# Kernel tail: the last 512 output columns of the last token tile go through TensorE and ScalarE, and the final chunk's waits are rearranged

A Trainium2 kernel in raw Bass, reviewed for correctness before it was run.

## The reference

~~~python
import jax, jax.numpy as jnp
from jax import lax
import numpy as np
D_MODEL = 2048
BATCH = 1
SEQ = 512
DEPTH = 1
CHUNK = 64
W_A = D_MODEL // 2
W_B = D_MODEL // 2
D_MIX = W_A + W_B
H_A = 8
D_K = W_A // H_A
D_V = W_A // H_A
CONV_WIDTH = 31
N_IN = 4 * W_A + 3 * W_B
EPS = 1e-6
LB_FLOOR = 1e-30
kernel_name = "hgrn2_conformer_hybrid_trunk"
def rmsnorm(x, g):
    xf = x.astype(jnp.float32)
    y = xf * lax.rsqrt(jnp.mean(xf * xf, axis=-1, keepdims=True) + EPS)
    return (y * g.astype(jnp.float32)).astype(x.dtype)
def layernorm(x, g, b):
    xf = x.astype(jnp.float32)
    mu = jnp.mean(xf, axis=-1, keepdims=True)
    var = jnp.mean(jnp.square(xf - mu), axis=-1, keepdims=True)
    y = (xf - mu) * lax.rsqrt(var + EPS)
    return (y * g.astype(jnp.float32) + b.astype(jnp.float32)).astype(x.dtype)
def layer_lower_bounds(lb_logits):
    p = jax.nn.softmax(lb_logits.astype(jnp.float32), axis=0)
    return jnp.cumsum(p, axis=0) - p[0:1]
def hgrn2_mixer(q, fz, iv, lb, norm_g):
    B, T, _ = q.shape
    nc = T // CHUNK
    def heads(u, d):
        return u.astype(jnp.float32).reshape(B, nc, CHUNK, H_A, d).transpose(1, 0, 3, 2, 4)
    lb_h = lb.astype(jnp.float32).reshape(H_A, 1, D_K)
    zq = heads(q, D_K) * (D_K ** -0.5)
    zf = heads(fz, D_K)
    v = heads(iv, D_V)
    log_lb = jnp.log(jnp.maximum(lb_h, LB_FLOOR))
    log_f = jnp.logaddexp(log_lb, jnp.log1p(-lb_h) + jax.nn.log_sigmoid(zf))
    k = (1.0 - lb_h) * jax.nn.sigmoid(-zf)
    causal = jnp.tril(jnp.ones((CHUNK, CHUNK), dtype=bool))[:, :, None]
    def step(S, inp):
        qc, kc, vc, gc = inp
        b = jnp.cumsum(gc, axis=-2)
        diff = b[..., :, None, :] - b[..., None, :, :]
        decay = jnp.where(causal, jnp.exp(jnp.where(causal, diff, 0.0)), 0.0)
        scores = jnp.einsum('bhtk,bhtsk,bhsk->bhts', qc, decay, kc)
        o = jnp.einsum('bhts,bhsv->bhtv', scores, vc) \
            + jnp.einsum('bhtk,bhkv->bhtv', qc * jnp.exp(b), S)
        b_last = b[..., -1:, :]
        S_new = jnp.exp(b_last[..., 0, :])[..., None] * S \
            + jnp.einsum('bhsk,bhsv->bhkv', kc * jnp.exp(b_last - b), vc)
        return S_new, o
    S0 = jnp.zeros((B, H_A, D_K, D_V), jnp.float32)
    _, o = lax.scan(step, S0, (zq, k, v, log_f))
    o = o.transpose(1, 0, 3, 2, 4).reshape(B, T, H_A, D_V)
    o = o * lax.rsqrt(jnp.mean(o * o, axis=-1, keepdims=True) + EPS) * norm_g.astype(jnp.float32)
    return o.reshape(B, T, W_A).astype(q.dtype)
def conformer_conv(u, ug, dw_k, dw_b, ln_g, ln_b):
    a = u * jax.nn.sigmoid(ug)
    y = lax.conv_general_dilated(
        a, dw_k.astype(a.dtype)[:, None, :],
        window_strides=(1,), padding=[(CONV_WIDTH - 1, 0)],
        dimension_numbers=('NWC', 'WIO', 'NWC'), feature_group_count=W_B)
    y = y + dw_b.astype(y.dtype)
    y = layernorm(y, ln_g, ln_b)
    return jax.nn.silu(y)
def setup_inputs(seed: int = 0) -> dict:
    key = jax.random.key(seed)
    ks = jax.random.split(key, 12)
    f32 = jnp.float32
    x = jax.random.normal(ks[0], (BATCH, SEQ, D_MODEL), f32)
    pre_norm_g = 1.0 + 0.05 * jax.random.normal(ks[1], (DEPTH, D_MODEL), f32)
    post_norm_g = 1.0 + 0.05 * jax.random.normal(ks[2], (DEPTH, D_MODEL), f32)
    w_in = jax.random.normal(ks[3], (DEPTH, D_MODEL, N_IN), f32) * D_MODEL ** -0.5
    lb_logits = 0.5 * jax.random.normal(ks[4], (DEPTH, W_A), f32)
    hg_norm_g = 1.0 + 0.05 * jax.random.normal(ks[5], (DEPTH, D_V), f32)
    dw_kernel = jax.random.normal(ks[6], (DEPTH, CONV_WIDTH, W_B), f32) * CONV_WIDTH ** -0.5
    dw_bias = 0.02 * jax.random.normal(ks[7], (DEPTH, W_B), f32)
    conv_ln_g = 1.0 + 0.05 * jax.random.normal(ks[8], (DEPTH, W_B), f32)
    conv_ln_b = 0.02 * jax.random.normal(ks[9], (DEPTH, W_B), f32)
    w_out = jax.random.normal(ks[10], (DEPTH, D_MIX, D_MODEL), f32) * D_MIX ** -0.5
    return {"x": x, "pre_norm_g": pre_norm_g, "post_norm_g": post_norm_g, "w_in": w_in,
            "lb_logits": lb_logits, "hg_norm_g": hg_norm_g, "dw_kernel": dw_kernel,
            "dw_bias": dw_bias, "conv_ln_g": conv_ln_g, "conv_ln_b": conv_ln_b, "w_out": w_out}
def reference(x, pre_norm_g, post_norm_g, w_in, lb_logits, hg_norm_g, dw_kernel,
              dw_bias, conv_ln_g, conv_ln_b, w_out):
    lower_bounds = layer_lower_bounds(lb_logits)
    split_pts = [W_A, 2 * W_A, 3 * W_A, 4 * W_A, 4 * W_A + W_B, 4 * W_A + 2 * W_B]
    for l in range(DEPTH):
        h = rmsnorm(x, pre_norm_g[l])
        proj = jnp.einsum('btd,dn->btn', h, w_in[l].astype(h.dtype))
        q, fz, iv, gate_a, u, ug, gate_b = jnp.split(proj, split_pts, axis=-1)
        o_a = hgrn2_mixer(q, fz, iv, lower_bounds[l], hg_norm_g[l]) * jax.nn.silu(gate_a)
        o_b = conformer_conv(u, ug, dw_kernel[l], dw_bias[l], conv_ln_g[l], conv_ln_b[l]) \
            * jax.nn.silu(gate_b)
        mixed = jnp.concatenate([o_a, o_b], axis=-1)
        y = jnp.einsum('btm,md->btd', mixed, w_out[l].astype(mixed.dtype))
        x = x + rmsnorm(y, post_norm_g[l])
    return x
_drawn_inputs = setup_inputs
def setup_inputs(seed=0):
    import zlib
    import numpy as np
    out = dict(_drawn_inputs(seed))
    spreads = {}
    factors = {'dw_bias': 3.836, 'conv_ln_g': 2.777, 'conv_ln_b': 7.651}
    for name, (base, spread) in spreads.items():
        noise = np.random.default_rng([zlib.crc32(name.encode()), seed]).standard_normal(out[name].shape)
        drawn = base * np.exp(spread * noise) if base else spread * noise
        out[name] = __import__('jax').numpy.asarray(drawn.astype(out[name].dtype))
    for name, factor in factors.items():
        out[name] = (out[name] * factor).astype(out[name].dtype)
    return out
~~~

## The kernel before

This version passed the check below.

Parts that the change does not touch are left out, as marked.

~~~python
from contextlib import ExitStack
import concourse.bass as bass
from concourse import mybir
def build_layer(nc, x, pre_norm_g, post_norm_g, w_in, lb_logits, hg_norm_g, dw_kernel, dw_bias,
                conv_ln_g, conv_ln_b, w_out, out):
    fp32, fp32r, i8 = mybir.dt.float32, mybir.dt.float32r, mybir.dt.int8
    ALU, ACT, AX = mybir.AluOpType, mybir.ActivationFunctionType, mybir.AxisListType
    ds = bass.ds
    P = 128
    _, T, D = x.shape
    W_A = lb_logits.shape[1]
    W_B = dw_bias.shape[1]
    TAPS = dw_kernel.shape[1]
    H = W_A // P
    J = W_B // P
    KT = D // P
    HK = KT // 2
    TT = T // P
    UW = HK * P
    RING = 4
    EPS, LB_FLOOR = 1e-6, 1e-30
    Q_SCALE = float(P) ** -0.5
    LN2_50 = 34.657359027997264
    WARM = 20
    FIRST = (0, 2, 1, 3)
    AHEAD = 2
    HEAD_U = 8
    V_STEPS = [(kind, u) for kind in ("P1", "P2", "P5", "P7", "P6", "P3", "P4") for u in range(KT // 4)]
    UNITS = [("UG", 0, 0), ("UG", 0, 1), ("U", 0, 0), ("U", 0, 1)]
# ... lines 30 to 34 left out
    N_HEAD = len(UNITS)
    UNIT_AT = {unit: n for n, unit in enumerate(UNITS)}
    SUMMED_IN_PLACE = ("P5", "P6", "P4")
    V_LOADS = [n for n, unit in enumerate(UNITS) if unit[1] not in SUMMED_IN_PLACE]
    V_RAW = {n: r for r, n in enumerate(V_LOADS)}
    NO_RAW = N_HEAD - len(V_LOADS)
    N_OUT = N_HEAD + H * HEAD_U
    CHUNKS = D // 512
    OUT_U = (W_A + W_B) // (2 * P)
    N_FAST = N_OUT + OUT_U
    HU = OUT_U // 2
    STEPS = [("P1", u) for u in range(HU)] + [("C", 0)] + [("P2", u) for u in range(HU)] + [("P5", u) for u in range(HU)]
    for at, kind in enumerate(("P6", "P7", "P3", "P4")):
        STEPS += [(kind, 0), (kind, 1), ("C", at + 1), (kind, 2), (kind, 3)]
    LAST_C = [("C", s) for s in range(5, OUT_U)]
    STEPS += LAST_C
    AT = {step: m for m, step in enumerate(STEPS)}
    N_END = N_FAST + len(STEPS)
    COL_C, COL_1, COL_2 = 512, 1024, 1536
    LOADS = [step for step in STEPS if step[0] not in ("P5", "P6", "P4")]
    RAW = {step: q for q, step in enumerate(LOADS)}
# ... lines 56 to 61 left out
    SUM_LANDED = {"P5": 16, "P6": 32, "P4": 48}
    SIDE = {step: i for i, step in enumerate([step for step in STEPS if step[0] in ("P5", "P6", "P7", "P3")])}
    SIDES = 3
    SUM_PARTS = ((0, 4), (4, 2), (6, 2))
    SUM_ORDER = [(n, at) for n in range(4) for at in range(3)]
    M_SUM = {done: at + 1 for at, done in enumerate(SUM_ORDER)}
    JOINED = {"c11": 2, "u2": 4, "u4": 5, "c22": 7, "u3": 9, "c12": 11, "c21": 13}
    SUM_OF = {"P7": 0, "P5": 1, "P6": 2, "P3": 3}
    COL_Q, COL_F, COL_V, COL_GA = 0, W_A, 2 * W_A, 3 * W_A
    COL_U, COL_UG, COL_GB = 4 * W_A, 4 * W_A + W_B, 4 * W_A + 2 * W_B
    HEAD_COLS = (COL_F, COL_Q, COL_GB, COL_GA)
# ... lines 73 to 77 left out
    V_X, OUT_X = ("P1", "P5", "P6", "P4"), ("P1", "P5", "P7", "P4")
    V_LANDED = {"P5": 16, "P6": 32, "P4": 48}
    V_SIDE = {step: i for i, step in enumerate([step for step in V_STEPS if step[0] in ("P5", "P7", "P6", "P3")])}
    S_LANDED = {"P5": 48, "P7": 48, "P6": 80, "P3": 80}
    S_ADDS_AFTER = {6: ("then", "minus", 16), 8: ("first", "minus", 16),
# ... lines 83 to 86 left out
    ADDS_AFTER = {RING + 1: ("P5", KT // 4 - 1)}
# ... lines 88 to 90 left out
    BSUM_AFTER = 6
    V_JOINED = {"P2": 2, "P5": 4, "P7": 8, "P6": 14, "P3": 16, "P4": 18}
    TAPS_AT = {}
# ... lines 94 to 102 left out
    LEVELS = {0: 64, 1: 32, 4: 4}
    MID_K, MID_Q = 2, 3
    WHOLE = 2
    RUN, GROUP = 8, 32
    GROUPS = P // GROUP
    MID_W = [GROUP - RUN * (i + 1) for i in range(3)]
    MID_AT = [GROUPS * sum(MID_W[:i]) for i in range(4)]
    MID = MID_AT[3]
    NEAR = 3 * P // 2
    NEAR_COPIES = 4
    MID_COPIES = 6
    COPIES = NEAR_COPIES + WHOLE + MID_COPIES + 1
    FOUR_MASK, TWO_MASK, NEAR_MASK = MID, MID + P // 2, MID + P
    HALF = T // 2
    PAIRS = [0, 1, 2] + [H // 2 + q for q in range(J // 2)] + [3]
    MIX_AT = [2 * q + r for q in PAIRS for r in range(2)]
    ctx = ExitStack()
    with ctx:
        def sb(name, shape, dt=fp32):
            return ctx.enter_context(nc.sbuf_tensor(name, shape, dt))
        def sems(names):
            return [ctx.enter_context(nc.semaphore(n)) for n in names.split()]
# ... lines 125 to 139 left out
        SQ_U = 6
# ... lines 141 to 143 left out
        PADW = TAPS - 1 + T
# ... lines 145 to 147 left out
        V_SUM = {"P5": v_then, "P7": v_first, "P6": v_then, "P3": v_first}
        v_bsum = [gates[:, 2 * u * T:2 * (u + 1) * T] for u in range(HU)]
        pair_c11, pair_c22 = part(0, 2), part(2, 2)
        bsum = [part(4 + 2 * u, 2) for u in range(HU)]
        pair_c21 = part(16, 2)
        sides = sb("sides", [P, 2 * SIDES * T], fp32r)
        side_hi = [sides[:, 2 * r * T:(2 * r + 1) * T] for r in range(SIDES)]
        side_lo = [sides[:, (2 * r + 1) * T:(2 * r + 2) * T] for r in range(SIDES)]
        y1 = part(12, TT)
        pair_c12 = part(18, 2)
        y0 = gates[:, D:2 * D]
        grow = work[0:KT, 0:P]
        gcol = work[:, T:T + KT]
        stage = work[:, 4 * T:4 * T + 3 * P]
        ident = sb("ident", [P, P])
        ones = sb("ones", [P, P])
        ones_r = sb("ones_r", [P, P], fp32r)
        near = sb("near", [P, 3 * HALF])[:, :]
        near_even, near_odd, near_two = (near[:, n * HALF:(n + 1) * HALF] for n in range(3))
        mask = sb("mask", [P, NEAR_MASK + P], i8)
        NPAR = TAPS + 4
        par = sb("par", [P, NPAR * J + 1])
        par3 = par[:, 0:NPAR * J].rearrange("p (n j) -> p n j", j=J)
        HGC = NPAR * J
        tap = sb("tap", [P, 2 * (TAPS + 1)])
        lnp = sb("lnp", [P, 2])
        lbw = sb("lbw", [P, 4 * H])
        lbp = sb("lbp", [P, 3 * H])
        hcur = sb("hcur", [P, 3])
        ebl = sb("ebl", [P, TT])
        ssq = sb("ssq", [P, TT * CHUNKS])
        rst = sb("rst", [P, 2 * TT])
        epsb = sb("epsb", [P, 1])
        EPSB = epsb[:, 0:1]
        near_mask = mask[:, NEAR_MASK:]
        banks = ctx.enter_context(nc.psum_tensor("banks", [P, 8 * 512], fp32))
        def bank(n, k=1):
            return banks[:, n * 512:(n + k) * 512]
# ... lines 186 to 206 left out
        (hc_ready, f_s, f_v, f_la, key_ready, q_taken) = sems(
            "hc_ready f_s f_v f_la key_ready q_taken")
        (v_turned, v_first_in, v_then_in, v_side_his, v_side_los, v_third, v_kept, v_joined, y_kept) = sems(
            "v_turned v_first_in v_then_in v_side_his v_side_los v_third v_kept v_joined y_kept")
        v_in = sems("v_in0 v_in1 v_in2 v_in3")
        v_added = sems("v_added0 v_added1 v_added2 v_added3")
        (lev_d, lev_e, lev_ready, kdec_e, kdec_ready, qdec_e, qdec_ready, ebl_ready) = sems(
            "lev_d lev_e lev_ready kdec_e kdec_ready qdec_e qdec_ready ebl_ready")
        (lev_done, vals_ready, kt_done, kt_taken, probs_done) = sems(
            "lev_done vals_ready kt_done kt_taken probs_done")
        (st_done, st_v, o_done, osq_done, osq_hi, norm_done, rs_s, on_done, head_done) = sems(
            "st_done st_v o_done osq_done osq_hi norm_done rs_s on_done head_done")
        (mhi_done, mlo_done, y_mm, y_taken, y_sq, y_ssum, y_rs, y_out) = sems(
            "mhi_done mlo_done y_mm y_taken y_sq y_ssum y_rs y_out")
        (first_in0, first_in1, first_in2, first_in3, fast_lo, m_summed, side_his, side_los, kept, joined, gained) = sems(
            "first_in0 first_in1 first_in2 first_in3 fast_lo m_summed side_his side_los kept joined gained")
        third_in = sems("third_in0 third_in1 third_in2 third_in3")
        added = sems("added0 added1 added2 added3")
        first_in = (first_in0, first_in1, first_in2, first_in3)
        block = ctx.enter_context(nc.Block())
        def cut(t, m, odd):
            return t.rearrange("p (g two m) -> p g two m", two=2, m=m)[:, :, odd, :]
        def mid(t, i, blocks=TT):
            t = t.rearrange("p (c x) -> p c x", c=blocks)[:, :, MID_AT[i]:MID_AT[i + 1]]
            return t.rearrange("p c (g w) -> p c g w", g=GROUPS)
        def after(t, i, blocks=TT):
            return t.rearrange("p (c g x) -> p c g x", c=blocks, g=GROUPS)[:, :, :, RUN * (i + 1):]
        def runs(t, m):
            return t.rearrange("p (g m) -> p g m", m=m)
        def every_block(m, blocks=TT):
            return m.rearrange("p (one t) -> p one t", one=1).broadcast_to([P, blocks, m.shape[1]])
        mix_t = mix[:, :].rearrange("p (m t) -> p m t", t=T)
        EARLY, LATE = slice(0, T // 2), slice(T // 2, T)
        def low(i, k, t):
            return mix_t[:, MIX_AT[i]:MIX_AT[i] + k, t]
        def high(i, k, t):
            return mix_t[:, MIX_AT[KT // 2 + i]:MIX_AT[KT // 2 + i] + k, t]
        def side(kind, u):
            return {"P5": low(2 * u, 2, LATE), "P6": high(2 * u, 2, LATE), "P3": high(2 * u, 2, EARLY),
                    "P7": low(2 * u, 2, EARLY)}[kind]
        def y_parts(tt):
            a = slice(tt % 2 * 512, (tt % 2 + 1) * 512)
            c = slice(tt * 512, (tt + 1) * 512)
            return (y0[:, c], y1[:, c], (pair_c11, pair_c21)[tt // 2][:, a], (pair_c12, pair_c22)[tt // 2][:, a])
        def out_parts(tt):
            w = 512 if tt == TT - 1 else D
            return [(a, a + w) for a in range(0, D, w)]
        def run_pairs(m):
            return [(2 * m * r, m * r) for r in range(P // (2 * m))]
        def x_tr_count(th, k):
            return k // 4 + 1 if th == 0 else KT // 4 + k // 4 + 1
        def quarter(h, th, half):
            return h[:, (th * KT + half * HK) * 2 * P:(th * KT + (half + 1) * HK) * 2 * P]
        def tokens(h, kt):
            return h.rearrange("p (two k t) -> p k two t", two=2, k=KT)[:, kt, :, :]
        def both_halves(t):
            return t.rearrange("p (two t) -> p two t", two=2)
        def token_tile(h, kt, tt):
            at = (tt // 2 * KT + kt) * 2 * P + tt % 2 * P
            return h[:, at:at + P]
        def v_block(row, col, n):
            heads = mix[:, col * H // 2 * T:(col + 1) * H // 2 * T].rearrange("p (a c k) -> p c a k", a=H // 2, c=TT)
            return heads[:, 2 * row + n, :, :]
        def by_head(t):
            return t.rearrange("p (a k) -> p a k", k=P)
# ... lines 272 to 279 left out
        def _(sp):
# ... lines 281 to 294 left out
            def conv_load(n):
                if n in V_RAW:
                    r = V_RAW[n]
                    used = V_LOADS[r - RING]
                    sp.wait_ge(raw_in[r % RING], 16 * (r // RING))
                    sp.wait_ge(lo_done, FIRST.index(used) + 1 if used < RING else used + 1)
                    if UNITS[n][0] == "V":
                        block, col = v_load_of(*UNITS[n][1:])
# ... lines 303 to 306 left out
                if n == BSUM_AFTER:
                    sp.wait_ge(x_ss, 3)
                    for u in range(HU):
                        sp.dma_start(v_bsum[u].rearrange("p (k c) -> p k c", c=512),
                                     w_in[0, v_rows(u), ds(COL_V2, 512)].rearrange("(k p) c -> p k c", p=P)).then_inc(v_in[u], 16)
            def x_load(tt):
                if tt < 2:
                    for half in range(2):
                        a, b = half * UW, (half + 1) * UW
                        sp.dma_start(mix[:, tt * D + a:tt * D + b], x[0, tt * P:(tt + 1) * P, a:b]).then_inc(x_in[2 * tt + half], 16)
                else:
                    sp.dma_start(mix[:, tt * D:(tt + 1) * D], x[0, tt * P:(tt + 1) * P, :]).then_inc(x_in[2 + tt], 16)
            def par_loads():
                dwr = dw_kernel[0].rearrange("w (j c) -> (w j) c", c=P)
                R1 = TAPS * J - P
                sp.dma_start(stage[:, 0:P], dwr[0:P, :]).then_inc(par_in, 16)
                sp.dma_start(stage[0:R1, P:2 * P], dwr[P:TAPS * J, :]).then_inc(par_in, 16)
                sp.dma_start(stage[R1:R1 + J, P:2 * P], dw_bias[0].rearrange("(j c) -> j c", c=P)).then_inc(par_in, 16)
                for n, v in enumerate((conv_ln_g, conv_ln_b, lb_logits)):
                    sp.dma_start(stage[n * J:(n + 1) * J, 2 * P:3 * P], v[0].rearrange("(j c) -> j c", c=P)).then_inc(par_in, 16)
                sp.dma_start(stage[3 * J:3 * J + 1, 2 * P:3 * P], hg_norm_g).then_inc(par_in, 16)
            x_load(0)
            x_load(1)
# ... lines 330 to 332 left out
            with sp.Fori(0, H) as h:
                for u in range(HEAD_U):
                    n = N_HEAD + HEAD_U * h + u
                    cut_before = held(sp, n - RING + 1)
                    sp.wait_ge(raw_in[u % RING], 16)
                    sp.wait_ge(lo_done, cut_before)
                    in_unit(n, u % RING, u % 2, HEAD_COLS[u // 2] + h * P)
            for s in range(OUT_U):
                n = N_OUT + s
                sp.wait_ge(raw_in[s % RING], 16 * ((n - NO_RAW) // RING))
                sp.wait_ge(lo_done, n - RING + 1)
                load_unit(n, s % RING, w_out[0, out_rows(s), 0:512], 512)
            for q, step in enumerate(LOADS):
                n = N_FAST + q
                sp.wait_ge(raw_in[q % RING], 16 * ((n - NO_RAW) // RING))
                if q < RING:
                    sp.wait_ge(lo_done, n - RING + 1)
                else:
                    used = LOADS[q - RING]
                    if AT[used] < 2:
                        sp.wait_ge(lo_done, N_FAST + AT[used] + 1)
                    else:
                        sp.wait_ge(fast_lo, AT[used] - 1)
                s, col = load_of(step)
                load_unit(n, q % RING, w_out[0, out_rows(s), ds(col, 512)], 512)
                if q == 0:
                    sp.wait_ge(lev_done, 4 * H)
                    sp.wait_ge(qdec_ready, H)
                if q < HU:
                    sp.dma_start(bsum[q].rearrange("p (k c) -> p k c", c=512),
                                 w_out[0, out_rows(q), ds(COL_2, 512)].rearrange("(k p) c -> p k c", p=P)).then_inc(first_in[q], 16)
            parts = 0
            for tt in range(TT):
                for a, b in out_parts(tt):
                    parts += 1
                    sp.wait_ge(y_out, parts)
                    sp.dma_start(out[0, tt * P:(tt + 1) * P, a:b], mix[:, tt * D + a:tt * D + b]).then_inc(stored, 16)
            sp.wait_ge(stored, 16 * parts)
        @block.gpsimd
        def _(pool):
            g = nc.gpsimd
            count = [0]
            def link(ins):
                count[0] += 1
                ins.then_inc(pool_c, 1)
                pool.wait_ge(pool_c, count[0])
            link(g.memset(ones[:], 1.0))
            link(g.memset(ident[:], 1.0))
            g.affine_select(out=ident[:], in_=ident[:], pattern=[[-1, P]], compare_op=ALU.is_equal,
                            fill=0.0, base=0, channel_multiplier=1).then_inc(ident_ready, 1)
            link(g.memset(mask[:], 1))
            def lo_unit(n, s, r):
                if not (isinstance(n, int) and n < RING):
                    pool.wait_ge(hi_done, n + 1)
                a = slice(s * UW, (s + 1) * UW)
                g.tensor_tensor(w_lo[:, a], w_raw[:, r * UW:(r + 1) * UW], w_hi[:, a].bitcast(fp32), ALU.subtract).then_inc(lo_done, 1)
# ... lines 389 to 493 left out
        def _(act):
            A = nc.scalar.activation
            def hi_unit(n, slot, q, first=False, squares=None, raw=None, units=1):
# ... lines 497 to 502 left out
                a = slice(slot * UW, (slot + 1) * UW)
                A(w_hi[:, a], w_raw[:, raw * UW:(raw + 1) * UW], ACT.Copy).then_inc(hi_done, units)
            def softplus_of_abs(src, tmp, sem, base):
                A(tmp, src, ACT.Abs).then_inc(sem, 1)
                act.wait_ge(sem, base + 1)
                A(tmp, tmp, ACT.Exp, scale=-1.0).then_inc(sem, 1)
                act.wait_ge(sem, base + 2)
                A(tmp, tmp, ACT.Ln, bias=1.0).then_inc(sem, 1)
            nc.scalar.preload_act_table_set("natural_log_exp_and_others")
            act.dma_start(grow, pre_norm_g[0].rearrange("(k c) -> k c", c=P)).then_inc(gain_in, 16)
            def x_root(tt, sums):
                act.wait_ge(x_ss, sums)
                A(rst[:, tt:tt + 1], ssq[:, tt:tt + 1], ACT.Ln, scale=1.0 / D, bias=EPSB).then_inc(x_ln, 1)
                act.wait_ge(x_ln, tt + 1)
                A(rst[:, tt:tt + 1], rst[:, tt:tt + 1], ACT.Exp, scale=-0.5).then_inc(x_rst, 1)
            def x_stats_halves(tt):
                for half in range(2):
# ... lines 520 to 526 left out
            def x_hi_part(th, k):
                act.wait_ge(x_tr, x_tr_count(th, k))
                A(h_pair(h_hi, th, k), x_pair(th, k), ACT.Copy, scale=gcol[:, k:k + 1]).then_inc(x_hi, 1)
            def x_stats_shared(tt):
                for half, a, b in ((0, tt * D, tt * D + UW), (1, tt * D + UW, tt * D + UW + 3 * UW // 4)):
# ... lines 532 to 535 left out
                act.wait_ge(x_bias, 2)
                A(rst[:, tt:tt + 1], ssq[:, 5 + 2 * tt:6 + 2 * tt], ACT.Ln, scale=1.0 / D, bias=ssq[:, 9:10]).then_inc(x_ln, 1)
                act.wait_ge(x_ln, tt + 1)
                A(rst[:, tt:tt + 1], rst[:, tt:tt + 1], ACT.Exp, scale=-0.5).then_inc(x_rst, 1)
            act.wait_ge(eps_ready, 1)
            x_stats_halves(0)
# ... lines 542 to 549 left out
            act.wait_ge(x_in[5], 16)
            A(gates[:, D:2 * D], mix[:, 3 * D:4 * D], ACT.Square, accum_out=ssq[:, 3:4]).then_inc(x_ss, 1)
            x_root(2, 3)
            x_root(3, 3)
# ... lines 554 to 660 left out
            def own(h, u, first):
# ... lines 662 to 678 left out
                if u == 4:
# ... lines 680 to 682 left out
                    A(near_odd, cut(bank(1), 1, 1)[:, :, 0], ACT.Copy, scale=Q_SCALE)
                    A(qry, bank(1), ACT.Copy, scale=Q_SCALE).then_inc(q_taken, 1)
                    for n in range(4):
                        act.wait_ge(lev_d, 7 * h + n + 1)
                        A(lev[n], lev[n], ACT.Exp).then_inc(lev_e, 1)
                if u == 5:
# ... lines 689 to 694 left out
                    A(cut(kmod, 1, 0), cut(kmod, 1, 0), ACT.Exp).then_inc(lev_e, 1)
                    A(cut(kmod, 1, 1), cut(key, 1, 1), ACT.Copy).then_inc(lev_e, 1)
                    if not first:
                        act.wait_ge(st_done, h)
# ... lines 699 to 703 left out
                if u == 6:
# ... lines 705 to 707 left out
                    act.wait_ge(unit_done, base + 6)
                    A(gates[:, ds(h * T, T)], bank(0), ACT.Copy).then_inc(gb_taken, 1)
            def late(g, u, first, last=False):
                if u == 0:
                    act.wait_ge(unit_done, N_HEAD + HEAD_U * (g + 1))
                    if not first:
                        act.wait_ge(head_done, g)
                    A(sgate, bank(1), ACT.Copy).then_inc(gate_taken, 1)
                    act.wait_ge(gate_taken, g + 1)
                    softplus_of_abs(sgate, t4, gate_s, 3 * g)
                if u == 1:
                    act.wait_ge(v_joined, V_JOINED["P4"])
                    if not first:
                        act.wait_ge(o_done, g)
                    A(vals, mix[:, ds(g * T, T)], ACT.Copy).then_inc(vals_ready, 1)
                    act.wait_ge(gate_ls, g + 1)
                    A(t4, t4, ACT.Exp).then_inc(gate_sig, 1)
                if u == 2:
                    act.wait_ge(kt_done, g + 1)
                    A(kdec[:, 0:T - P], XB[:, 0:T - P], ACT.Copy).then_inc(kt_taken, 1)
                if u == SQ_U:
                    act.wait_ge(o_done, g + 1)
# ... lines 730 to 732 left out
                    if not last:
                        act.wait_ge(osq_done, 2 * g + 1)
                        A(sq_hi, t4, ACT.Copy).then_inc(osq_hi, 1)
                if u == 7:
                    act.wait_ge(norm_done, g + 1)
                    A(t1, XB, ACT.Ln, scale=1.0 / P, bias=EPSB).then_inc(rs_s, 1)
                    act.wait_ge(rs_s, 2 * g + 1)
                    A(t1, t1, ACT.Exp, scale=-0.5).then_inc(rs_s, 1)
            def head_step(h, u, q0, squares=None):
                base = N_HEAD + HEAD_U * h
# ... lines 743 to 762 left out
            def mix_hi(at):
# ... lines 764 to 767 left out
                else:
                    act.wait_ge(ln_v, 7 * (m - H + 1))
                A(tokens(h_hi, at), both_halves(mix[:, m * T:(m + 1) * T]), ACT.Copy).then_inc(mhi_done, 1)
            squares = [0]
            def square(c, tt, y):
                if squares[0]:
                    act.wait_ge(y_sq, squares[0])
                squares[0] += 1
                A(near[:, 0:512], y, ACT.Square, accum_out=ssq[:, tt * CHUNKS + (c - 1) % CHUNKS:tt * CHUNKS + (c - 1) % CHUNKS + 1]).then_inc(y_sq, 1)
            def out_hi(s):
                n = N_OUT + s + AHEAD
# ... lines 779 to 782 left out
            def fast_hi(m):
# ... lines 784 to 795 left out
                act.wait_ge(unit_done, N_FAST + m - RING + 1)
                A(w_hi[:, a], src, ACT.Copy).then_inc(hi_done, 1)
            def side_rounded(kind, u):
                i = SIDE[kind, u]
                act.wait_ge(m_summed, M_SUM[SUM_OF[kind], max(0, u - 1)])
                if i >= SIDES:
                    prev = [step for step in SIDE if SIDE[step] == i - SIDES][0]
                    act.wait_ge(unit_done, N_FAST + AT[prev] + 1)
                A(side_hi[i % SIDES].rearrange("p (k t) -> p k t", k=2), side(kind, u), ACT.Copy).then_inc(side_his, 1)
            def keep(step, pair, b):
                act.wait_ge(unit_done, N_FAST + AT[step] + 1)
                A(pair, bank(b, 2), ACT.Copy).then_inc(kept, 1)
            for at in range(6):
                mix_hi(at)
# ... lines 810 to 821 left out
            for m, (kind, u) in enumerate(STEPS):
# ... lines 823 to 833 left out
                if (kind, u) == ("P6", 1):
                    act.wait_ge(joined, JOINED["c11"])
                    for tt in (0, 1):
                        square(2, tt, pair_c11[:, tt * 512:(tt + 1) * 512])
                if (kind, u) == ("C", 1):
                    keep(("P5", 3), pair_c12, 4)
                if (kind, u) == ("P4", 0):
                    act.wait_ge(joined, JOINED["c22"])
                    for tt in (0, 1):
                        square(3, 2 + tt, pair_c22[:, tt * 512:(tt + 1) * 512])
                if (kind, u) == ("P4", 1):
                    act.wait_ge(side_los, len(SIDE))
                    for tt in range(TT):
                        act.dma_start(mix[:, tt * D:(tt + 1) * D], x[0, tt * P:(tt + 1) * P, :]).then_inc(res_in, 16)
                if (kind, u) == ("P4", 3):
                    act.wait_ge(joined, JOINED["c12"])
                    for tt in (0, 1):
                        square(3, tt, pair_c12[:, tt * 512:(tt + 1) * 512])
            act.wait_ge(joined, JOINED["c21"])
            for tt in (0, 1):
                square(2, 2 + tt, pair_c21[:, tt * 512:(tt + 1) * 512])
            act.wait_ge(y_ssum, 2 * TT)
            for tt in range(TT):
                act.wait_ge(y_mm, TT - 1 + tt + 1)
                square(1, tt, bank(tt))
                act.wait_ge(y_sq, squares[0])
                A(rst[:, tt:tt + 1], ssq[:, tt * CHUNKS:tt * CHUNKS + 1], ACT.Ln, scale=1.0 / D,
                  bias=rst[:, TT + tt:TT + tt + 1]).then_inc(y_rs, 1)
                act.wait_ge(y_rs, 2 * tt + 1)
                A(rst[:, tt:tt + 1], rst[:, tt:tt + 1], ACT.Exp, scale=-0.5).then_inc(y_rs, 1)
        @block.vector
        def _(dve):
            V = nc.vector
            V.memset(epsb[:], EPS).then_inc(eps_ready, 1)
            V.memset(apad[0][:, 0:TAPS - 1], 0.0)
            V.memset(apad[1][:, 0:TAPS - 1], 0.0)
            def x_scale(tt):
                for half in range(2):
                    x_scale_half(tt, half)
            def x_scale_half(tt, half):
                dve.wait_ge(x_rst, tt + 1)
                a = mix[:, tt * D + half * UW:tt * D + (half + 1) * UW]
                V.tensor_scalar(a, a, rst[:, tt:tt + 1], None, ALU.mult).then_inc(x_scaled, 1)
            def x_lo_part(th, k):
                dve.wait_ge(x_hi, KT * th + 2 * (k // 2) + 2)
                V.scalar_tensor_tensor(h_pair(h_lo, th, k), x_pair(th, k), gcol[:, k:k + 1], h_pair(h_hi, th, k).bitcast(fp32),
                                       ALU.mult, ALU.subtract).then_inc(x_lo, 1)
            dve.wait_ge(ident_ready, 1)
            V.tensor_copy(ones_r[:, :], ones[:, :])
# ... lines 883 to 1151 left out
            def late(g, u, first, last=False):
# ... lines 1153 to 1181 left out
                if u == 7:
# ... lines 1183 to 1185 left out
                    dve.wait_ge(gate_ready, g + 1)
                    V.scalar_tensor_tensor(mix[:, ds(g * T, T)], t1, par[:, HGC:HGC + 1], sgate, ALU.mult, ALU.mult).then_inc(head_done, 1)
            for u in range(HEAD_U):
                if u < 4:
# ... lines 1190 to 1242 left out
            def join(step, out, b, pair, joins=0, op=ALU.add):
                dve.wait_ge(unit_done, N_FAST + AT[step] + 1)
                if joins:
                    dve.wait_ge(joined, joins)
                for n in range(2):
                    a = slice(n * 512, (n + 1) * 512)
                    V.tensor_tensor(out[:, a], bank(b + n), pair[:, a], op).then_inc(joined, 1)
            def gain(c, pair, sq):
                dve.wait_ge(y_sq, sq)
                dve.wait_ge(gain_in, 32)
                for n in range(2):
# ... lines 1254 to 1266 left out
            for m, (kind, u) in enumerate(STEPS):
# ... lines 1268 to 1271 left out
                if (kind, u) == ("P1", 3):
                    dve.wait_ge(gain_in, 32)
                    for tt in range(TT):
                        dve.wait_ge(y_mm, tt + 1) if tt < TT - 1 else dve.wait_ge(unit_done, N_FAST)
                        take_y(0, tt, y0[:, tt * 512:(tt + 1) * 512], bank(tt))
                if kind == "P2" and u < 2:
# ... lines 1278 to 1290 left out
                if (kind, u) == ("P7", 1):
                    dve.wait_ge(kept, 2)
                    join(("P6", 3), pair_c21, 6, pair_c21, op=ALU.subtract)
                    dve.wait_ge(kept, 3)
                    dve.wait_ge(joined, JOINED["u2"])
                    V.tensor_tensor(pair_c12, pair_c12, pair_c21, ALU.add).then_inc(joined, 1)
                if (kind, u) == ("P3", 1):
                    join(("P7", 3), pair_c22, 4, pair_c12, JOINED["u4"])
                    join(("P7", 3), pair_c21, 4, pair_c21)
                if (kind, u) == ("P4", 1):
                    join(("P3", 3), pair_c12, 6, pair_c12)
                if (kind, u) == ("C", 4):
                    gain(3, pair_c22, TT + 4)
            join(("P4", 3), pair_c21, 4, pair_c21, JOINED["u3"], ALU.subtract)
            gain(3, pair_c12, TT + 6)
            gain(2, pair_c21, TT + 8)
            for tt in range(TT):
                a = slice(TT + tt, TT + tt + 1)
                V.tensor_reduce(rst[:, a], ssq[:, tt * CHUNKS + 1:(tt + 1) * CHUNKS], AX.X, ALU.add).then_inc(y_ssum, 1)
            dve.wait_ge(y_ssum, TT)
            for tt in range(TT):
                a = slice(TT + tt, TT + tt + 1)
                V.tensor_scalar(rst[:, a], rst[:, a], 1.0 / D, EPS, ALU.mult, ALU.add).then_inc(y_ssum, 1)
            dve.wait_ge(res_in, 16 * TT)
            for tt in range(TT):
                dve.wait_ge(y_sq, TT * (CHUNKS - 1) + tt + 1)
                take_y(1, tt, y1[:, tt * 512:(tt + 1) * 512], bank(tt))
                dve.wait_ge(y_rs, 2 * (tt + 1))
                dve.wait_ge(y_taken, TT * (CHUNKS - 1) + tt + 1)
                for c, y in enumerate(y_parts(tt)):
                    out_c = mix[:, tt * D + c * 512:tt * D + (c + 1) * 512]
                    ins = V.scalar_tensor_tensor(out_c, y, rst[:, tt:tt + 1], out_c, ALU.mult, ALU.add)
                    if tt == TT - 1 or c == CHUNKS - 1:
                        ins.then_inc(y_out, 1)
        @block.tensor
        def _(pe):
            mm = nc.tensor.matmul
            pe.wait_ge(ident_ready, 1)
            def keep_warm(n):
                for _ in range(n):
                    mm(OB[:, 3 * P:], ident[:, :], ident[:, :], start=True, stop=True)
            keep_warm(WARM)
            pe.wait_ge(gain_in, 16)
            nc.tensor.transpose(bank(0)[:, 0:KT], grow, ident[0:KT, 0:KT]).then_inc(gain_t, 1)
            def x_transposes(th, tt, k0, k1, mark):
                for k in range(k0, k1):
                    if k == 0 and tt == 3:
                        pe.wait_ge(x_scaled3, 1)
# ... lines 1339 to 1384 left out
            for n in range(RING):
# ... lines 1386 to 1392 left out
                if n == 1:
# ... lines 1394 to 1397 left out
                    nc.tensor.transpose(bank(2)[:, 2 * P:2 * P + last], stage[0:last, 2 * P:3 * P],
                                        ident[0:last, 0:last]).then_inc(par_t, 1)
            def project(n, slot, half, b):
                pe.wait_ge(lo_done, n + 1)
# ... lines 1402 to 1444 left out
            def slot(g, u, first, last=False):
# ... lines 1446 to 1499 left out
                if u == SQ_U:
                    if last:
                        pe.wait_ge(osq_done, 2 * g + 1)
                        mm(XB, ones[:, :], t4, start=True, stop=True).then_inc(norm_done, 1)
                        return
                    pe.wait_ge(osq_done, 2 * (g + 1))
                    mm(XB, ones_r[:, :], sq_hi, start=True, stop=False)
                    mm(XB, ones_r[:, :], sq_lo, start=False, stop=True).then_inc(norm_done, 1)
            def head(h, first, second):
                for u in range(HEAD_U):
# ... lines 1510 to 1520 left out
                    if first and u == 4:
                        pe.wait_ge(ysum_done, J)
                        mm(bank(2), ones[:, :], lnr, start=True, stop=True).then_inc(mean_done, 1)
                    if second and u == 0:
                        pe.wait_ge(vacc_done, J)
                        mm(bank(3), ones[:, :], t3, start=True, stop=True).then_inc(var_done, 1)
            head(0, True, False)
            head(1, False, True)
# ... lines 1529 to 1539 left out
            for s in range(OUT_U):
# ... lines 1541 to 1546 left out
                for tt in range(TT):
# ... lines 1548 to 1550 left out
                    if s == OUT_U - 1 and tt < TT - 1:
                        ins.then_inc(y_mm, 1)
                ins.then_inc(unit_done, 1)
            for m, (kind, u) in enumerate(STEPS[:-len(LAST_C)]):
                pe.wait_ge(lo_done, N_FAST + m + 1) if m < 2 else pe.wait_ge(fast_lo, m - 1)
                if kind == "C":
                    if u == 0:
                        pe.wait_ge(y_sq, TT)
                    for tt in range(TT):
                        ins = out_products(m % RING, u, tt, u == 0, False)
                    ins.then_inc(unit_done, 1)
                    continue
                if (kind, u) in SIDE:
                    pe.wait_ge(side_los, SIDE[kind, u] + 1)
                if u == 0 and kind in ("P5", "P7"):
                    pe.wait_ge(kept, {"P5": 2, "P7": 3}[kind])
                if u == 0 and kind in ("P6", "P3", "P4"):
                    pe.wait_ge(joined, JOINED[{"P6": "c11", "P3": "u2", "P4": "u3"}[kind]])
                block_products(kind, u, m % RING, SIDE, OUT_X)
            for tt in range(TT):
                for kind, s in LAST_C:
                    m = AT[kind, s]
                    pe.wait_ge(fast_lo, m - 1)
                    ins = out_products(m % RING, s, tt, False, s == OUT_U - 1)
                ins.then_inc(y_mm, 1)
_INS = ["x", "pre_norm_g", "post_norm_g", "w_in", "lb_logits", "hg_norm_g", "dw_kernel", "dw_bias",
        "conv_ln_g", "conv_ln_b", "w_out"]
def kernel(**inputs):
    import numpy as np
    import concourse.bacc as bacc
    from concourse.bass_utils import run_bass_kernel_spmd
    nc = bacc.Bacc("TRN2", target_bir_lowering=False, num_devices=1, dynamic_dma_scratch_size=2048)
    arrays, args = {}, []
    for name in _INS:
        a = np.ascontiguousarray(inputs[name])
        arrays[f"in_{name}"] = a
        args.append(nc.dram_tensor(f"in_{name}", a.shape, mybir.dt.from_np(a.dtype), kind="ExternalInput").ap())
    shape = inputs["x"].shape
    args.append(nc.dram_tensor("out_y", shape, mybir.dt.float32, kind="ExternalOutput").ap())
    build_layer(nc, *args)
    r = run_bass_kernel_spmd(nc, [arrays], core_ids=[0])
    return r.results[0]["out_y"]
~~~

## The change

The end of the kernel is bound by VectorE, which scales four chunks per token tile and adds the residual. The change gives the last chunk of the last tile to TensorE. An identity matmul puts the residual into `bank(4)`, a matmul with a diagonal of inverse RMS values adds the scaled y, and ScalarE copies the sum back for its own store. VectorE also takes each final y chunk out of PSUM as soon as its matmuls end, so that it works alongside ScalarE's sum of squares.

~~~diff
--- before.py
+++ after.py
@@ -163,8 +163,10 @@
         ones = sb("ones", [P, P])
         ones_r = sb("ones_r", [P, P], fp32r)
         near = sb("near", [P, 3 * HALF])[:, :]
         near_even, near_odd, near_two = (near[:, n * HALF:(n + 1) * HALF] for n in range(3))
+        root_diag = near[:, 512:512 + P]
+        last_part = mix[:, TT * D - 512:TT * D]
         mask = sb("mask", [P, NEAR_MASK + P], i8)
         NPAR = TAPS + 4
         par = sb("par", [P, NPAR * J + 1])
         par3 = par[:, 0:NPAR * J].rearrange("p (n j) -> p n j", j=J)
@@ -221,8 +223,9 @@
         (first_in0, first_in1, first_in2, first_in3, fast_lo, m_summed, side_his, side_los, kept, joined, gained) = sems(
             "first_in0 first_in1 first_in2 first_in3 fast_lo m_summed side_his side_los kept joined gained")
         third_in = sems("third_in0 third_in1 third_in2 third_in3")
         added = sems("added0 added1 added2 added3")
+        (root_tile, scaled_part, y_out_act) = sems("root_tile scaled_part y_out_act")
         first_in = (first_in0, first_in1, first_in2, first_in3)
         block = ctx.enter_context(nc.Block())
         def cut(t, m, odd):
             return t.rearrange("p (g two m) -> p g two m", two=2, m=m)[:, :, odd, :]
@@ -249,9 +252,9 @@
             c = slice(tt * 512, (tt + 1) * 512)
             return (y0[:, c], y1[:, c], (pair_c11, pair_c21)[tt // 2][:, a], (pair_c12, pair_c22)[tt // 2][:, a])
         def out_parts(tt):
             w = 512 if tt == TT - 1 else D
-            return [(a, a + w) for a in range(0, D, w)]
+            return [(a, a + w) for a in range(0, D - 512 if tt == TT - 1 else D, w)]
         def run_pairs(m):
             return [(2 * m * r, m * r) for r in range(P // (2 * m))]
         def x_tr_count(th, k):
             return k // 4 + 1 if th == 0 else KT // 4 + k // 4 + 1
@@ -366,9 +369,11 @@
                 for a, b in out_parts(tt):
                     parts += 1
                     sp.wait_ge(y_out, parts)
                     sp.dma_start(out[0, tt * P:(tt + 1) * P, a:b], mix[:, tt * D + a:tt * D + b]).then_inc(stored, 16)
-            sp.wait_ge(stored, 16 * parts)
+            sp.wait_ge(y_out_act, 1)
+            sp.dma_start(out[0, T - P:T, D - 512:D], last_part).then_inc(stored, 16)
+            sp.wait_ge(stored, 16 * (parts + 1))
         @block.gpsimd
         def _(pool):
             g = nc.gpsimd
             count = [0]
@@ -860,8 +865,12 @@
                 A(rst[:, tt:tt + 1], ssq[:, tt * CHUNKS:tt * CHUNKS + 1], ACT.Ln, scale=1.0 / D,
                   bias=rst[:, TT + tt:TT + tt + 1]).then_inc(y_rs, 1)
                 act.wait_ge(y_rs, 2 * tt + 1)
                 A(rst[:, tt:tt + 1], rst[:, tt:tt + 1], ACT.Exp, scale=-0.5).then_inc(y_rs, 1)
+            act.wait_ge(y_rs, 2 * TT)
+            A(root_diag, ident[:, :], ACT.Copy, scale=rst[:, TT - 1:TT]).then_inc(root_tile, 1)
+            act.wait_ge(scaled_part, 1)
+            A(last_part, bank(4), ACT.Copy).then_inc(y_out_act, 1)
         @block.vector
         def _(dve):
             V = nc.vector
             V.memset(epsb[:], EPS).then_inc(eps_ready, 1)
@@ -1312,13 +1321,13 @@
                 a = slice(TT + tt, TT + tt + 1)
                 V.tensor_scalar(rst[:, a], rst[:, a], 1.0 / D, EPS, ALU.mult, ALU.add).then_inc(y_ssum, 1)
             dve.wait_ge(res_in, 16 * TT)
             for tt in range(TT):
-                dve.wait_ge(y_sq, TT * (CHUNKS - 1) + tt + 1)
+                dve.wait_ge(y_mm, TT - 1 + tt + 1)
                 take_y(1, tt, y1[:, tt * 512:(tt + 1) * 512], bank(tt))
                 dve.wait_ge(y_rs, 2 * (tt + 1))
                 dve.wait_ge(y_taken, TT * (CHUNKS - 1) + tt + 1)
-                for c, y in enumerate(y_parts(tt)):
+                for c, y in enumerate(y_parts(tt) if tt < TT - 1 else y_parts(tt)[:CHUNKS - 1]):
                     out_c = mix[:, tt * D + c * 512:tt * D + (c + 1) * 512]
                     ins = V.scalar_tensor_tensor(out_c, y, rst[:, tt:tt + 1], out_c, ALU.mult, ALU.add)
                     if tt == TT - 1 or c == CHUNKS - 1:
                         ins.then_inc(y_out, 1)
@@ -1572,8 +1581,13 @@
                     m = AT[kind, s]
                     pe.wait_ge(fast_lo, m - 1)
                     ins = out_products(m % RING, s, tt, False, s == OUT_U - 1)
                 ins.then_inc(y_mm, 1)
+            pe.wait_ge(res_in, 16 * TT)
+            pe.wait_ge(joined, JOINED["c21"])
+            mm(bank(4), ident[:, :], last_part, start=True, stop=False)
+            pe.wait_ge(root_tile, 1)
+            mm(bank(4), root_diag, y_parts(TT - 1)[CHUNKS - 1], start=False, stop=True).then_inc(scaled_part, 1)
 _INS = ["x", "pre_norm_g", "post_norm_g", "w_in", "lb_logits", "hg_norm_g", "dw_kernel", "dw_bias",
         "conv_ln_g", "conv_ln_b", "w_out"]
 def kernel(**inputs):
     import numpy as np
~~~

## The check

The check is the build for the chip, then a run in the instruction-level simulator with its race detector on. The run must end, and the outputs must be finite and agree with the reference within bounds. The ways it can end:

A. it passes
B. a data race: two accesses to the same memory (SBUF, PSUM or DRAM) that nothing orders, a PSUM bank conflict among them
C. a semaphore race: a wait that different increments can meet, or an increment or clear that is not ordered with a wait and can change what the wait sees
D. deadlock or hang: instructions wait on each other for ever, whether the build finds the cycle, the simulator stops, or the run times out
E. NaN or inf turns up in an output or on the way
F. wrong values: finite, but they differ from the reference by more than the check allows
G. a read of memory that was never written or still holds another tile's data, or an access out of bounds
H. the build refuses the kernel: no space, an operand or instruction that the hardware rules do not allow, or a check of the builder such as low-precision accumulation
I. the chip stops the program with an error

## The review, before the run

**Banks 0 to 3 at the tail (highest risk).** PE finishes token tile `tt` in `bank(tt)` and increments `y_mm`.
- ScalarE runs `act.wait_ge(y_mm, TT - 1 + tt + 1)` and then `square(1, tt, bank(tt))`, which reads all 512 columns on 128 partitions.
- VectorE used to run `dve.wait_ge(y_sq, TT * (CHUNKS - 1) + tt + 1)` before `take_y(1, tt, ..., bank(tt))`. Its read of the bank therefore followed ScalarE's read.
- VectorE now runs `dve.wait_ge(y_mm, TT - 1 + tt + 1)`, the same threshold ScalarE uses: 4, 5, 6, 7.

Nothing orders the two reads any more. The later `dve.wait_ge(y_rs, 2 * (tt + 1))` stands after `take_y`, so it does not help. For tt = 0 both engines can be released by the same increment. By the cycle table in the Trainium skill's VectorE page, the reads last about 0.57 µs (172 + 512 cycles at 1.2 GHz) and 0.66 µs (120 + 512 at 0.96 GHz), so they overlap.

No value is damaged by a read against a read as such. But the Trainium skill's PSUM page says two engines on one bank and quadrant collide, and it includes ScalarE reads against VectorE reads.

The rest of the kernel seems to respect this. `x_lo_part` waits for `KT * th + 2 * (k // 2) + 2`, not `k + 1`. At 256 columns per k, that is until ScalarE has read both halves of the bank. The data alone would not need the longer wait. The open question is whether the detector counts read against read.

**Bank 4.** Its last user is P4, read by `join(("P4", 3), pair_c21, 4, ...)`. The `joined` counts are 2, 4, 5, 7, 9, 11, 13, so `pe.wait_ge(joined, JOINED["c21"])` waits for the last one. The two matmuls are `start=True, stop=False` and then `start=False, stop=True` in one bank, with no other group there. ScalarE reads after `scaled_part`. Safe.

**Operand `pair_c22`.** `y_parts(3)[3]` is `pair_c22[:, 512:1024]`. `gain(3, pair_c22, TT + 4)` precedes the P4 join in VectorE's order, so `joined` 13 covers it. The kernel already relies on in-order completion, for example with `near_odd` before `q_taken`. Safe.

**`last_part`.** It is columns 3D+1536 to 4D of `mix`.
- The residual lands under `res_in` 64, and PE waits for the full count.
- VectorE's `[:CHUNKS - 1]` stops at 3D+1536, so it neither reads nor writes this part.
- ScalarE overwrites it only after the second matmul, which follows the first on PE.
- SP stores it after `y_out_act`. Safe.

**`root_diag`.** Columns 512 to 639 of `near` do not meet the squares' junk in `near[:, 0:512]`. The heads that used `near_two` are long finished. ScalarE waits for `y_rs` 8, which is 2 × 4 increments, before using `rst[:, 3:4]` as scale. PE waits for `root_tile`. Copy with a per-partition scale is already used for `gcol`. Safe.

**Counts.** `y_out` gets 3 + 3 = 6, and SP waits for 1 to 6. `stored` gets 7 × 16 = 112, which equals `16 * (parts + 1)`. All of `out` is written. `y_taken` still reaches 12 + tt + 1. Each new semaphore has one producer and one increment.

**Deadlock.** The chain PE last C, ScalarE roots, `root_tile`, PE diagonal matmul, ScalarE copy, SP store has no back edge. `res_in` is issued earlier, at ("P4", 1).

**Numerics and build.** The diagonal is symmetric, so lhsT needs no transpose. The result is residual + rst·y in fp32. `ident` and `near` are fp32. `work` is transposed with `ident`, so the pairs very likely are fp32 too, and a 512-wide fp32 matmul already exists. Three more semaphores and no new SBUF are a small risk.

**Least trust:** the `y_mm` wait in front of `take_y(1, ...)`. It leaves a ScalarE and a VectorE read of one PSUM bank unordered.

A 0.29, B 0.62, C 0.01, D 0.02, E 0.01, F 0.02, G 0.01, H 0.02, I 0.00

Forecast: B

## The result

The version failed with a data race.

~~~text
PsumBankConflict: PSUM bank conflict (core 0): Activation READ(banks) and the earlier DVE READ(banks) both use PSUM bank 0, partitions 0-31, and nothing orders them: the earlier instruction is DVE instruction #1015 and engine Activation is only synchronized with DVE instructions through #1014. Two engines may not access one 2048-byte PSUM bank within the same 32-partition quadrant at the same time, reads included and whether or not their bytes overlap (here partitions 0-127 on DVE and 0-127 on Activation): the bank is one single-ported RAM per partition and the hardware does not arbitrate. On trn2 the NEFF runs to completion and NRT reports TRAINIUM_NC_ERROR_TYPE_PSUM_COLLISION (NRT_EXEC_COMPLETED_WITH_ERR, code 1004), a colliding read can return corrupted data and a colliding Activation or DVE write is mostly dropped; measured for every pairing of a PE write, an Activation read or write and a DVE read or write in one block, clean across quadrants and across banks. Order the two with a semaphore wait, or put them on different banks. (neuron-cc's scheduler fences such pairs, in a pass concourse does not run; Tile serializes the accesses to each PSUM bank.)
Prior Instruction I-3420 : DVE TensorTensor wait:S[y_mm]>=4 out=[dt.float32@work_set+6144:[[10496, 128], [1, 512]]] in=[dt.float32@banks_set:[[4096, 128], [1, 512]], dt.float32@gates_set+512:[[4096, 128], [1, 512]]] op=AluOpType.mult  update:S[y_taken]++1
Current Instruction I-1866 : ACT Activation wait:S[y_sq]>=12 out=[dt.float32@near_set:[[768, 128], [1, 512]], dt.float32@ssq_set:[[16, 128], [1, 1]]] in=[dt.float32@banks_set:[[4096, 128], [1, 512]], 0, 1, 0] func=ActivationFunctionType.Square  update:S[y_sq]++1
~~~

## The repair

A later version passed the same check. Against the failing version:

~~~diff
--- before.py
+++ after.py
@@ -1316,19 +1316,19 @@
             for tt in range(TT):
                 a = slice(TT + tt, TT + tt + 1)
                 V.tensor_reduce(rst[:, a], ssq[:, tt * CHUNKS + 1:(tt + 1) * CHUNKS], AX.X, ALU.add).then_inc(y_ssum, 1)
             dve.wait_ge(y_ssum, TT)
             for tt in range(TT):
                 a = slice(TT + tt, TT + tt + 1)
                 V.tensor_scalar(rst[:, a], rst[:, a], 1.0 / D, EPS, ALU.mult, ALU.add).then_inc(y_ssum, 1)
             dve.wait_ge(res_in, 16 * TT)
             for tt in range(TT):
-                dve.wait_ge(y_mm, TT - 1 + tt + 1)
+                dve.wait_ge(y_sq, TT * (CHUNKS - 1) + tt + 1)
                 take_y(1, tt, y1[:, tt * 512:(tt + 1) * 512], bank(tt))
                 dve.wait_ge(y_rs, 2 * (tt + 1))
                 dve.wait_ge(y_taken, TT * (CHUNKS - 1) + tt + 1)
                 for c, y in enumerate(y_parts(tt) if tt < TT - 1 else y_parts(tt)[:CHUNKS - 1]):
                     out_c = mix[:, tt * D + c * 512:tt * D + (c + 1) * 512]
                     ins = V.scalar_tensor_tensor(out_c, y, rst[:, tt:tt + 1], out_c, ALU.mult, ALU.add)
                     if tt == TT - 1 or c == CHUNKS - 1:
                         ins.then_inc(y_out, 1)
         @block.tensor
~~~

## Why

With T = 512 and D = 2048 the constants are TT = 4 and CHUNKS = 4. At the tail, PE finishes the second output chunk of token tile `tt` in `bank(tt)` and increments `y_mm`, so tile 0 makes it 4. Two engines then read that bank:

- ScalarE, for the sum of squares: `act.wait_ge(y_mm, TT - 1 + tt + 1)`, then `square(1, tt, bank(tt))`.
- VectorE, for the gain multiply into `y1`: `take_y(1, tt, y1[:, tt * 512:(tt + 1) * 512], bank(tt))`.

Before the change VectorE waited on `dve.wait_ge(y_sq, TT * (CHUNKS - 1) + tt + 1)`. Twelve squares come earlier: four for chunk 0, which `pe.wait_ge(y_sq, TT)` counts, and eight for chunks 2 and 3. The values 13 to 16 are therefore the completions of `square(1, tt, ...)`, and VectorE read each bank after ScalarE had finished with it.

The change put `dve.wait_ge(y_mm, TT - 1 + tt + 1)` there. This still covers the data dependence on the matmul. It drops the order between the two readers, since both now wait for the same `y_mm` value and neither waits for the other. VectorE's next wait on ScalarE, `dve.wait_ge(y_rs, 2 * (tt + 1))`, stands after the read. ScalarE has no wait on `y_taken` before its square.

The message fits tile 0. The DVE instruction waits for `y_mm` 4, reads `banks_set` at offset 0 and writes `work_set+6144`, which is 12 × 512, the start of `y1 = part(12, TT)`. The Activation instruction waits for `y_sq` 12, the twelve earlier squares, and reads the same bank.

ScalarE's last wait on VectorE is `act.wait_ge(y_ssum, 2 * TT)`. Its eighth increment belongs to the VectorE instruction just before the first `take_y(1, ...)`. That agrees with "only synchronized with DVE instructions through #1014" and the conflict at #1015.

The repair changes one line and restores the `y_sq` wait. It cures the fault and does not merely quiet the checker. The increment sits on the square itself, so the bank read is complete when VectorE starts. Because that square waited for `y_mm`, the matmul is covered as well. No added wait on ScalarE is needed, because ScalarE always reads first.

The price is that VectorE again takes each chunk after ScalarE instead of beside it. How much time that costs is not shown.

The rest of the change is not involved: `bank(4)` with the identity and diagonal matmuls, `root_diag`, `last_part`, the shortened chunk loop, the extra store and the three new semaphores all remain in the version that passed.

The tool reported only tile 0. Tiles 1 to 3 have the same pair of waits and the same missing order, but no run shows a report for them. The message names the DVE read as the earlier one. That is the order in which this simulation met them, and nothing in the code fixes it. A copy into SBUF that both engines then read might keep some overlap (not run).

## On a chip

Yes, if the two reads overlap in time, which nothing prevents and which releasing both from one `y_mm` increment makes likely. The Trainium skill's PSUM page reports that ScalarE and VectorE reads of one bank and quadrant raised the collision error on every execute measured, with status 1004, and that colliding reads mostly return wrong data; here that could spoil the sum of squares, the `y1` chunk or both. No chip run of this kernel is shown.

## The review in hindsight

The review was right, in letter and in cause. The deciding step was to set the new wait beside ScalarE's, "the same threshold ScalarE uses: 4, 5, 6, 7", and then to see that the `y_rs` wait comes too late. The tool named that very pair of instructions on bank 0.

One sentence is wrong: "No value is damaged by a read against a read as such." The bank is a single-ported RAM with no arbitration, and a colliding read can return corrupted data, as the tool message says. The same review goes on to cite the collision rule, which includes ScalarE reads against VectorE reads, so the one open question it states, and the one stated ground for the 0.29 left on A, is doubt about the detector.

The remark on `x_lo_part`, that its wait is longer than the data needs (true for even k; for odd k the two are equal), was a sound way to test that doubt. The removed line was evidence on this very pair: VectorE's operands there come from the bank and from `gates`, not from ScalarE's square, yet it waited for that square.

## What to carry to other kernels

When a wait is relaxed to the producer's semaphore because the data is ready then, list every other engine that touches the same PSUM bank and quadrant, readers included. Two reads on different engines need an order there just as a write and a read do, whether or not their bytes overlap. Before removing a wait that looks longer than the data dependence requires, find out what else it was holding off, such as a bank conflict. If two engines are released by the same semaphore value and then touch the same quadrant of one bank, look for another wait that orders the two accesses; if there is none, they race.
